# A change to a kernel

A Trainium2 kernel in Tile. Each change is traced through the code before it is run; then its result is given, and at the end why.

## The inputs

From the reference program:

~~~python
D_MODEL = 1024
BATCH = 1
SEQ = 512
DEPTH = 1
HEAD_DIM = 64
DSA_HEADS = 8
DIFF_HEADS = 4
DIFF_DIM = 64
IDX_HEADS = 8
IDX_DIM = 64
TOPK_MAX = 256
D_FF = 4 * D_MODEL
ROPE_THETA = 10000.0
EPS = 1e-6
Q_BLOCK = 128
NEG = -1e30
DSA_W = DSA_HEADS * HEAD_DIM
DIFF_W = DIFF_HEADS * 2 * DIFF_DIM
MIX_W = DSA_W + DIFF_W
IN_SIZES = (DSA_W, DSA_W, DSA_W,
            IDX_HEADS * IDX_DIM, IDX_DIM, IDX_HEADS,
            DIFF_W, DIFF_W, DIFF_W)
IN_COLS = int(sum(IN_SIZES))
SPLIT_POINTS = tuple(int(v) for v in np.cumsum(IN_SIZES)[:-1])
f32 = jnp.float32
N_HEADS_ATTN = 8
N_KV_HEADS = 2
HEAD_DIM_ATTN = 64
ATTN_GROUP = N_HEADS_ATTN // N_KV_HEADS
WINDOW = 128
ATTN_BLOCK = WINDOW
N_REL_BUCKETS = 32
REL_MAX_DISTANCE = 128
N_HEADS_MLSTM = 4
HEAD_DIM_MLSTM = 128
MLSTM_CHUNK = 64
CONV_WIDTH = 5
ATTN_Q_W = N_HEADS_ATTN * HEAD_DIM_ATTN
ATTN_KV_W = N_KV_HEADS * HEAD_DIM_ATTN
MLSTM_W = N_HEADS_MLSTM * HEAD_DIM_MLSTM
MLSTM_GATE_W = 2 * 2 * N_HEADS_MLSTM
def setup_inputs(seed=0):
    out = dict(first_inputs(seed))
    for name, value in second_inputs(seed + 1).items():
        if name != "x":
            out[name + "_2"] = value
    return out
def setup_inputs(seed=0):
    import zlib
    import numpy as np
    out = dict(_drawn_inputs(seed))
    spreads = {}
    factors = {'g_post_mix': 2.721,
     'g_pre_mlp': 2.857,
     'g_post_mlp': 2.903,
     'lambda_q1': 8.0,
     'norm1_g_2': 8.0,
     'attn_q_gain_2': 8.0,
     'attn_k_gain_2': 8.0,
     'attn_sink_2': 8.0,
     'rel_bias_table_2': 2.926,
     'mlstm_conv_b_2': 64.0,
     'mlstm_out_gain_2': 8.0,
     'merge_b_2': 8.0,
     'norm2_g_2': 4.714,
     'b_router_group_2': 5.27,
     'b_router_expert_2': 7.163}
    for name, (base, spread) in spreads.items():
        noise = np.random.default_rng([zlib.crc32(name.encode()), seed]).standard_normal(out[name].shape)
        drawn = base * np.exp(spread * noise) if base else spread * noise
        out[name] = __import__('jax').numpy.asarray(drawn.astype(out[name].dtype))
    for name, factor in factors.items():
        out[name] = (out[name] * factor).astype(out[name].dtype)
    return out
~~~

## The kernel

This version passes the check below. Parts that the changes do not touch are left out, as marked.

~~~python
import math
from contextlib import ExitStack
import numpy as np
import concourse.bass as bass
import concourse.tile as tile
from concourse import mybir
F32 = mybir.dt.float32
F32R = mybir.dt.float32r
BF16 = mybir.dt.bfloat16
I32 = mybir.dt.int32
U32 = mybir.dt.uint32
AF = mybir.ActivationFunctionType
ALU = mybir.AluOpType
AX = mybir.AxisListType
PSUM = bass.MemoryType.PSUM
DRAM = bass.MemoryType.DRAM
P = 128
S = 512
NT = S // P
D = 1024
KD = D // P
# ... lines 22 to 29 left out
C_LE = C_CAUST + 128
C_GE = C_LE + 128
C_LT = C_GE + 128
C_COS = C_LT + 128
C_SIN = C_COS + 256
C_IOTA = C_SIN + 256
# ... lines 36 to 42 stand in the diff
    j = np.arange(P)
    c[:, C_ID:C_ID + 128] = np.eye(P)
    c[:, C_CAUS:C_CAUS + 128] = np.where(j[None] <= p[:, None], 0.0, NEG)
    c[:, C_CAUST:C_CAUST + 128] = np.where(j[None] >= p[:, None], 0.0, NEG)
    c[:, C_LE:C_LE + 128] = p[:, None] <= j[None]
    c[:, C_GE:C_GE + 128] = p[:, None] >= j[None]
# ... lines 49 to 60 left out
            c[:, C_TOK + 2 * t + k] = 2 * (t * P + p) + k + 1
    rel = np.arange(512) - 255
    n = np.abs(rel)
    nf = np.maximum(n, 1).astype(f)
    large = 8 + (np.log(nf / f(8)).astype(f) / f(math.log(128 / 8)) * f(8)).astype(np.int32)
    large = np.minimum(large, 15)
# ... lines 67 to 72 stand in the diff
def tile_kernel(tc, I, out, dbg=None, stop=None):
    nc = tc.nc
    cst = I["cst"]
    root = ExitStack()
    const = root.enter_context(tc.tile_pool(name="const", bufs=1))
    small = root.enter_context(tc.tile_pool(name="small", bufs=4))
    wpool = tc.alloc_tile_pool(name="wpool", bufs=1)
    apool = tc.alloc_tile_pool(name="apool", bufs=1)
    hpool = tc.alloc_tile_pool(name="hpool", bufs=1, side="right")
    PS = {"pool": None, "lay": None}
    ident = const.tile([P, 128], F32, name="ident")
    nc.sync.dma_start(ident, cst[:, C_ID:C_ID + 128])
    mhalf = const.tile([P, 8], F32, name="mhalf")
    nc.gpsimd.memset(mhalf, -0.5)
    Ah = apool.tile([P, KD, S], F32R, name="Ah")
    Al = apool.tile([P, KD, S], F32R, name="Al")
    ctr = [0]
    def uid():
        ctr[0] += 1
        return ctr[0]
    def psum_layout(**lay):
        if PS["pool"] is not None:
            PS["pool"].release()
            PS["pool"] = None
        if lay:
            PS["pool"] = tc.alloc_tile_pool(name=f"ps{uid()}", bufs=1, space=PSUM, reuse_waits="tile")
            PS["lay"] = lay
    def bank(tag):
        return PS["pool"].tile([P, 512], F32, tag=tag, bufs=PS["lay"][tag], name=f"{tag}{uid()}")
    def mm3(ps, ah, al, bh, bl, first, last):
        nc.tensor.matmul(ps, ah, bh, start=first, stop=False)
        nc.tensor.matmul(ps, ah, bl, start=False, stop=False)
        nc.tensor.matmul(ps, al, bh, start=False, stop=last)
    def split(hi, lo, src, scale=None, lo_eng=nc.vector):
        if scale is None:
            nc.scalar.activation(hi, src, AF.Copy)
            return lo_eng.tensor_tensor(lo, src, hi.bitcast(F32), op=ALU.subtract)
        nc.scalar.activation(hi, src, AF.Copy, scale=scale)
        return nc.vector.scalar_tensor_tensor(lo, src, scale, hi.bitcast(F32), op0=ALU.mult, op1=ALU.subtract)
    WK = 2
    NRAW, NWS = 3, 12
    wload, lo_engine = [None], [nc.vector]
    def wunit(w2d, r0, cols, to=(wpool, "ws", NWS)):
        n = sum(c[1] for c in cols)
        raw = wpool.tile([P, WK, 512], F32, tag="raw", bufs=NRAW, name=f"raw{uid()}")
# ... lines 118 to 122 left out
        pool, tag, bufs = to
        hi = pool.tile([P, WK, 512], F32R, tag=tag, bufs=bufs, name=f"wh{uid()}")
        lo = pool.tile([P, WK, 512], F32R, tag=tag, bufs=bufs, name=f"wl{uid()}")
# ... lines 126 to 131 left out
    def lin_tok(A, w2d, cols, evac, KT=KD, r0=0, W=None):
        n = sum(c[1] for c in cols)
        W = W or weights(w2d, r0, KT, cols)
# ... lines 135 to 145 left out
    def lin_T(A, w2d, cols, evac, KT=KD, halves=None, W=None):
        nf = sum(c[1] for c in cols) // P
        W = W or weights(w2d, 0, KT, cols)
        def blk(ps, f, c0, c1, ks=range(KT)):
# ... lines 150 to 156 left out
        if halves:
            pss = [bank(tag) for tag in halves]
# ... lines 159 to 206 left out
    def transpose4(src, nblk=4):
        ps = bank("t")
# ... lines 209 to 225 left out
    def norm_to_A(xt, grow, t):
# ... lines 227 to 231 left out
        ss = small.tile([P, 1], F32, tag="ss", name=f"ss{uid()}")
        nc.vector.tensor_tensor(ss, s2[:, 0:1], s2[:, 1:2], op=ALU.add)
        rs = rstd(ss, 1, 1.0 / D)
        for c in range(2):
            cl = slice(c * 512, (c + 1) * 512)
# ... lines 237 to 249 left out
        if dbg is not None and name in dbg:
# ... lines 251 to 256 left out
    hp = nrm.enter_context(tc.tile_pool(name="nrm1", bufs=1))
    gv = hpool.tile([P, D], F32, tag="h", bufs=2, name="gv")[0:KD, 0:P]
# ... lines 259 to 261 left out
    xt, us = [], []
    cols_i = [(O_QI, 256), (O_KI, 72)]
    for t in range(NT):
        xt.append(hp.tile([P, D], F32, name=f"xt{t}"))
# ... lines 266 to 272 left out
    for t in range(NT):
        for half in range(2):
            ps = transpose4(xt[t][:, half * 512:(half + 1) * 512])
            for j in range(4):
                k = half * 4 + j
                split(Ah[:, k, t * P:(t + 1) * P], Al[:, k, t * P:(t + 1) * P], ps[:, j * P:(j + 1) * P],
                      scale=gx[:, k:k + 1])
    for t in range(NT):
        h = hpool.tile([P, D], F32, tag="h", bufs=2, name=f"h{uid()}")
        ss = small.tile([P, 1], F32, tag="ss", name=f"ss{uid()}")
        nc.scalar.activation(h, xt[t], AF.Square, accum_out=ss)
# ... lines 284 to 289 left out
    ap1 = att.enter_context(tc.tile_pool(name="att1", bufs=1, reuse_waits="tile"))
# ... lines 291 to 309 left out
    for i, nm in enumerate(("lambda_q1", "lambda_k1", "lambda_q2", "lambda_k2")):
# ... lines 311 to 314 left out
    nc.vector.tensor_reduce(ls, lp, axis=AX.X, op=ALU.add)
# ... lines 316 to 320 left out
    apA = spa.enter_context(tc.tile_pool(name="sparse", bufs=1, reuse_waits="tile"))
# ... lines 322 to 331 left out
        nc.vector.tensor_tensor(dst, t1, t2, op=ALU.add)
# ... lines 333 to 338 left out
    def ev_idx0(t, ps):
# ... lines 340 to 345 left out
        def post():
            tp = transpose4(r[:, 256:384], 1)
            cl = slice(t * P, (t + 1) * P)
# ... lines 349 to 354 left out
    def ev_rope(dst):
        def ev(t, ps):
            r = a2("r")
            rope(r.rearrange("p (h d) -> p h d", d=64), ps, t, 8)
            def post():
                tp = transpose4(r)
# ... lines 361 to 394 left out
    def softmax_scores(q, k, b, mask, scale, accum=None):
        n = (b + 1) * P
        ps = bank("s")
# ... lines 398 to 406 left out
        ps = transpose4(p, b + 1)
# ... lines 408 to 432 left out
        for kb in range(b + 1):
# ... lines 434 to 461 left out
    def d_pv(it, pT):
# ... lines 463 to 466 left out
        for kb in range(b + 1):
# ... lines 468 to 471 left out
        ss = small.tile([P, 4], F32, tag="ss4", name=f"ssd{b}")
# ... lines 473 to 480 left out
        ps = transpose4(m)
# ... lines 482 to 491 left out
    run(lin_tok(A, w_in, cols_i, ev_idx0, W=per_row(us)), lin_tok(A, w_in, [(O_QI + 256, 256)], ev_idx1),
        lin_tok(A, w_in, [(O_QA, 512)], ev_rope(qaT)))
# ... lines 494 to 506 left out
    xp = tc.alloc_tile_pool(name="xp", bufs=1, side="right", reuse_waits="tile")
    x1 = xp.tile([P, NT, D], F32, name="x1")
# ... lines 509 to 511 left out
    hp = nrm.enter_context(tc.tile_pool(name="nrm2", bufs=1, side="right", reuse_waits="tile"))
# ... lines 513 to 515 left out
        ss = small.tile([P, 1], F32, tag="ss", name=f"ss{uid()}")
        nc.vector.tensor_tensor(ss, st[:, 0, t:t + 1], st[:, 1, t:t + 1], op=ALU.add)
        rs = rstd(ss, 1, 1.0 / D)
        for c, (src, dst) in enumerate((y0, y1)):
# ... lines 520 to 527 left out
        W = [per_row([wunit(w_out, 512 + u * WK * P, [(c * 512, 512)], *([(hp, "wx", 4)] if c else []))
                      for u in range(2)]) for c in range(2)]
# ... lines 530 to 563 left out
    up = mlp.enter_context(tc.tile_pool(name="mlp", bufs=1, reuse_waits="tile"))
# ... lines 565 to 573 left out
    dram = root.enter_context(tc.tile_pool(name="dram", bufs=1, space=DRAM))
    y_d = dram.tile([2 * S, D], F32, name="y_d")
# ... lines 576 to 596 left out
    def lin_down(c, evac):
        cols = [(c * 512, 512)]
        ns = DFF // 512
        pss = [bank("mm") for _ in range(NT)]
# ... lines 601 to 605 left out
        for s in range(ns - 2):
            W = weights(w_down, s * 512, 4, cols)
# ... lines 608 to 614 left out
        W = weights(w_down, (ns - 2) * 512, 8, cols)
# ... lines 616 to 626 left out
        nc.scalar.activation(j, ps, AF.Square, accum_out=st[:, 0, t:t + 1])
# ... lines 628 to 630 left out
        nc.scalar.activation(y1, ps, AF.Square, accum_out=st[:, 1, t:t + 1])
# ... lines 632 to 654 left out
    tp2 = att.enter_context(tc.tile_pool(name="tmp2", bufs=1, reuse_waits="tile"))
    ap2 = att.enter_context(tc.tile_pool(name="att2", bufs=1, reuse_waits="tile"))
    def a2(nm):
        return tp2.tile([P, 512], F32, tag="a2", bufs=7, name=f"{nm}{uid()}")
    gq = tc.alloc_tile_pool(name="gq", bufs=1, side="right", reuse_waits="tile")
# ... lines 660 to 665 left out
    for i, nm in enumerate(("attn_q_gain_2", "attn_k_gain_2")):
        for k in range(2):
            nc.sync.dma_start(vrow[64 + i:65 + i, k * 64:(k + 1) * 64], I[nm])
    ps = bank("t")
# ... lines 670 to 683 left out
    ps = bank("t")
# ... lines 685 to 689 left out
    nc.sync.dma_start(toe_d, bass.AP(tensor=rel_d.tensor, offset=rel_d.offset + 127,
                                     ap=[[512, 8], [-1, P], [1, 384]]))
# ... lines 692 to 699 left out
    gv = gq.tile([P, NT, 2, 65], F32, name="gv")
    nc.gpsimd.memset(gv[:, :, :, 64:65], 1.0)
    def ev_gq(t, ps):
        r = a2("gq")
        nc.scalar.activation(r, ps, AF.Square)
        ss = small.tile([P, 8], F32, tag="ss8", name=f"ss8{uid()}")
# ... lines 706 to 712 left out
    def ev_gkv(t, ps):
# ... lines 714 to 716 left out
        ss = small.tile([P, 8], F32, tag="ss8", name=f"ss8{uid()}")
# ... lines 718 to 723 left out
        def post():
            tp = transpose4(r, 2)
            cl = slice(t * P, (t + 1) * P)
            split(gkh[:, :, cl], gkl[:, :, cl], tp[:, 0:256].rearrange("p (j t) -> p j t", t=P),
                  scale=vecs[:, 65:66])
# ... lines 729 to 748 left out
    gi = ap2.tile([P, 2, NT, 4], F32, name="gi")
# ... lines 750 to 775 left out
    nc.scalar.activation(fl(e_), fl(e_), AF.Exp, scale=-1.0)
# ... lines 777 to 794 left out
    B = [g32(f"B{i}") for i in range(4)]
# ... lines 796 to 807 left out
    cur = 0
    for k in range(7):
# ... lines 810 to 813 left out
        cur = 1 - cur
# ... lines 815 to 830 left out
    mr = g32("mr")
    nc.vector.tensor_tensor(fl(mr), fl(bcum), fl(mu), op=ALU.add)
# ... lines 833 to 869 left out
        ps = bank("s")
# ... lines 871 to 879 left out
    def g_tr(it, r):
        sm, k0, k1, w = r
        tp = transpose4(sm, k1 - k0 + 1)
# ... lines 883 to 888 left out
    def g_pv(it, r):
# ... lines 890 to 895 left out
        for kb in range(k0, k1 + 1):
# ... lines 897 to 910 left out
        if h % 2 == 1:
            tp = transpose4(gs["mt"])
# ... lines 913 to 927 left out
    def m_weights(h, r):
        for d in range(2):
# ... lines 930 to 937 left out
            for Sb in range(NT):
                kS = Sb if d == 0 else NT - 1 - Sb
                for T in (range(Sb, NT) if d == 0 else range(Sb + 1)):
                    src = rd if T == Sb else rp
                    nc.scalar.activation(w[:, wo(d, Sb, T):wo(d, Sb, T) + P], src[:, T * P:(T + 1) * P], AF.Exp,
                                         scale=-1.0, bias=B[abs(T - Sb)][:, d, kS, h:h + 1])
# ... lines 944 to 955 left out
    def m_values(h, wt):
        hh = a2("hh")
        ss = small.tile([P, NT], F32, tag="ss4", name=f"ssm{h}")
        mt = a2("mmt")
        for T in range(NT):
            num = bank("o").rearrange("p (d c) -> p d c", d=2)
            for d in range(2):
                srcs = list(range(T + 1)) if d == 0 else list(range(T, NT))
# ... lines 964 to 979 left out
        tp = transpose4(mt)
# ... lines 981 to 1008 left out
    xp = tc.alloc_tile_pool(name="xp2", bufs=1, side="right", reuse_waits="tile")
    x2 = xp.tile([P, NT, D], F32, name="x2")
    for t in range(NT):
        nc.sync.dma_start(x2[:, t, :], x1_d[t * P:(t + 1) * P, :])
# ... lines 1013 to 1022 left out
    split(yah, yal, yaT)
    split(ymh, yml, ymT)
    uh, ul = Ah, Al
    for c in range(2):
# ... lines 1027 to 1030 left out
        def ev_m(f, ps):
            nc.vector.scalar_tensor_tensor(g2[:, f, :], g2[:, f, :], 1.0, ps, op0=ALU.add, op1=ALU.mult)
            nc.vector.tensor_tensor(g1[:, f, :], g1[:, f, :], g2[:, f, :], op=ALU.add)
            split(uh[:, c * 4 + f, :], ul[:, c * 4 + f, :], g1[:, f, :], scale=0.5)
        run(lin_T((yah, yal), I["w_branch_attn_2"][0], [(c * 512, 512)], ev_a, KT=4))
        run(lin_T((ymh, yml), I["w_branch_mlstm_2"][0], [(c * 512, 512)], ev_m, KT=4))
# ... lines 1037 to 1046 stand in the diff
    psum_layout(mm=4, t=3, s=1)
    rt1 = tc.alloc_tile_pool(name="rt1", bufs=1, reuse_waits="tile")
    wr = rt1.tile([P, KD, 36], F32, name="wr")
    nc.sync.dma_start(wr[:, :, 0:4], I["w_router_group_2"][0].rearrange("(k p) g -> p k g", p=P))
    nc.sync.dma_start(wr[:, :, 4:36], I["w_router_expert_2"][0].rearrange("(k p) g -> p k g", p=P))
    nc.vector.tensor_tensor(wr, wr, gcol[:, :, None].to_broadcast([P, KD, 36]), op=ALU.mult)
# ... lines 1053 to 1055 left out
    g_n2 = load_row(rt1, I["norm2_g_2"], D, bufs=1)
    LG = rtp.tile([P, NT, 36], F32, name="LG")
    h_d = dram.tile([S, D], F32, name="h_d")
    s2 = rt1.tile([P, NT, 2], F32, name="s2")
    def ev_o(c):
        def ev(t, ps):
            xc = x2[:, t, c * 512:(c + 1) * 512]
# ... lines 1063 to 1065 left out
            def logits():
                lp_ = bank("s")
# ... lines 1068 to 1074 left out
            def post():
                tp = transpose4(xc)
                nc.scalar.activation(hT.rearrange("p j t -> p (j t)"), tp, AF.Copy)
# ... lines 1078 to 1081 left out
            ss = small.tile([P, 1], F32, tag="ss", name=f"ss{uid()}")
            nc.vector.tensor_tensor(ss, s2[:, t, 0:1], s2[:, t, 1:2], op=ALU.add)
            rs[t] = rstd(ss, 1, 1.0 / D)
            h = rt1.tile([P, D], F32, tag="h", bufs=2, name=f"h2_{t}")
            for c_ in range(2):
                cl = slice(c_ * 512, (c_ + 1) * 512)
                nc.vector.scalar_tensor_tensor(h[:, cl], x2[:, t, cl], rs[t], g_n2[:, cl], op0=ALU.mult, op1=ALU.mult)
            nc.gpsimd.dma_start(h_d[t * P:(t + 1) * P, :], h)
# ... lines 1090 to 1094 left out
    dump("x2", x2)
    if stop == "x2":
        for q in (rt1, apool, wpool, rawp, rtp, xp):
            q.release()
        psum_layout()
        root.close()
        return
    rt1.release()
    apool.release()
    wpool.release()
# ... lines 1105 to 1158 stand in the diff
    ltf = recw.rearrange("p q e -> p (q e)")[:, 0:128]
    nc.sync.dma_start(ltf, cst[:, C_LT:C_LT + 128])
    nc.vector.tensor_copy(ltb, ltf)
    nc.vector.memset(oneb, 1.0)
    tokc = rt("tokc", [8])
    nc.sync.dma_start(tokc, cst[:, C_TOK:C_TOK + 8])
    g4 = LG[:, :, 0:4]
    gm = rt("gm", [NT])
    nc.vector.tensor_reduce(gm, g4, axis=AX.X, op=ALU.max)
    gmb = gm[:, :, None].to_broadcast([P, NT, 4])
    oh4 = rt("oh4", [NT, 4])
    nc.vector.tensor_tensor(oh4, g4, gmb, op=ALU.is_equal)
    nc.vector.scalar_tensor_tensor(oh4, oh4, -1000.0, iota[:, None, 0:4].to_broadcast([P, NT, 4]),
                                   op0=ALU.mult, op1=ALU.add)
    gix = rt("gix", [NT])
    nc.vector.tensor_reduce(gix, oh4, axis=AX.X, op=ALU.min)
    nc.vector.tensor_tensor(oh4, oh4, gix[:, :, None].to_broadcast([P, NT, 4]), op=ALU.is_equal)
    esel = rt("esel", [NT, 8, 4])
    nc.vector.tensor_tensor(esel, LG[:, :, 4:36].rearrange("p t (g j) -> p t j g", g=4),
                            oh4[:, :, None, :].to_broadcast([P, NT, 8, 4]), op=ALU.mult)
    ein = rt("ein", [NT, 8])
    nc.vector.tensor_reduce(ein, esel, axis=AX.X, op=ALU.add)
    v8 = rt("v8", [NT, 8])
    i8 = rt("i8", [NT, 8], U32)
# ... lines 1183 to 1185 left out
    eid = rt("eid", [NT, 2])
    nc.vector.tensor_copy(eid, i8[:, :, 0:2])
    nc.vector.tensor_scalar(gix, gix, 1000.0, 8.0, op0=ALU.add, op1=ALU.mult)
    nc.vector.tensor_tensor(eid, eid, gix[:, :, None].to_broadcast([P, NT, 2]), op=ALU.add)
    ohe = rt("ohe", [2 * NT, NE])
    nc.vector.tensor_tensor(ohe, iota[:, None, 0:NE].to_broadcast([P, 2 * NT, NE]),
                            eid.rearrange("p t j -> p (t j)")[:, :, None].to_broadcast([P, 2 * NT, NE]),
                            op=ALU.is_equal)
    ohs = rt("ohs", [NT, NE], BF16)
    oh2 = ohe.rearrange("p (t j) e -> p t j e", j=2)
    nc.vector.tensor_tensor(ohs, oh2[:, :, 0, :], oh2[:, :, 1, :], op=ALU.add)
    pps = bank("s")
    for t in range(NT + 1):
        dst = pps[:, t * NE:(t + 1) * NE]
        for u in range(t):
            nc.tensor.matmul(dst, oneb, ohs[:, u, :], start=u == 0, stop=t == NT and u == NT - 1)
        if t < NT:
            nc.tensor.matmul(dst, ltb, ohs[:, t, :], start=t == 0, stop=True)
    prod = recw
    for t in range(NT):
        nc.vector.tensor_tensor(prod[:, 2 * t:2 * t + 2, :], ohe[:, 2 * t:2 * t + 2, :],
                                pps[:, None, t * NE:(t + 1) * NE].to_broadcast([P, 2, NE]), op=ALU.mult)
    pj = rt("pj", [2 * NT])
    nc.vector.tensor_reduce(pj, prod, axis=AX.X, op=ALU.add)
    rec = rt("rec", [2 * NT, NE], F32R)
# ... lines 1211 to 1217 stand in the diff
        pg = rt("pg", [NT])
        nc.vector.tensor_reduce(pg, gex, axis=AX.X, op=ALU.add)
        nc.vector.reciprocal(pg, pg)
        e2 = rt("e2", [NT])
        nc.vector.tensor_tensor(e2, v8[:, :, 1], v8[:, :, 0], op=ALU.subtract)
        nc.scalar.activation(e2, e2, AF.Exp)
        den = rt("den", [NT])
        nc.vector.tensor_scalar(den, e2, 1.0, None, op0=ALU.add)
        nc.vector.reciprocal(den, den)
        nc.vector.tensor_tensor(wgt[:, :, 0], den, pg, op=ALU.mult)
        nc.vector.tensor_tensor(wgt[:, :, 1], wgt[:, :, 0], e2, op=ALU.mult)
# ... lines 1229 to 1382 stand in the diff
        add_direct(t)
    mo.close()
    rawp.release()
    ps_moe.close()
    ovs = ExitStack()
    op = ovs.enter_context(tc.tile_pool(name="ov", bufs=1, reuse_waits="tile"))
    ops = ovs.enter_context(tc.tile_pool(name="ov_ps", bufs=1, space=PSUM))
# ... lines 1390 to 1397 stand in the diff
        with tc.For_i(0, NE, 1) as i:
            idx = op.tile([P, 2], I32, tag="idx", name=f"idx{blk}")
            wv = op.tile([P, 1], F32, tag="wv", name=f"wv{blk}")
            for k in range(2):
                nc.sync.dma_start(idx[:, k:k + 1], tb_i[k][bass.ds(i, 1), :].rearrange("o p -> p o"))
# ... lines 1403 to 1409 stand in the diff
                tp = ops.tile([P, 512], F32, tag="tr", name=f"otp{blk}{half}")
                for j in range(4):
                    nc.tensor.transpose(tp[:, j * P:(j + 1) * P], xv[:, half * 4 + j, :], ident)
                nc.vector.tensor_copy(xT[:, half * 4:half * 4 + 4, :].rearrange("p j s -> p (j s)"), tp)
            gu = []
            for nm, w_ in (("g", wg_d), ("u", wu_d)):
                w = op.tile([P, KD, 512], F32, tag="w" + nm, name=f"ow{nm}{blk}")
                nc.sync.dma_start(w, w_[bass.ds(i, 1)].rearrange("o (p j) f -> p (o j) f", j=KD))
                ps = ops.tile([P, 512], F32, tag="p" + nm, name=f"op{nm}{blk}")
                for j in range(KD):
                    nc.tensor.matmul(ps, xT[:, j, :], w[:, j, :], start=j == 0, stop=j == KD - 1)
                gu.append(ps)
            a_ = op.tile([P, 512], F32, tag="act", name=f"oact{blk}")
            nc.scalar.activation(a_, gu[0], AF.Silu)
            nc.vector.tensor_tensor(a_, a_, gu[1], op=ALU.mult)
            tp = ops.tile([P, 512], F32, tag="tr", name=f"oat{blk}")
            av = a_.rearrange("s (p j) -> s j p", j=4)
            for j in range(4):
                nc.tensor.transpose(tp[:, j * P:(j + 1) * P], av[:, j, :], ident)
            aT = op.tile([P, 4, P], F32, tag="aT", name=f"oaT{blk}")
            nc.vector.tensor_copy(aT.rearrange("p j s -> p (j s)"), tp)
            w = op.tile([P, 4, D], F32, tag="wd", name=f"owd{blk}")
            nc.sync.dma_start(w, wd_d[bass.ds(i, 1)].rearrange("o (p j) d -> p (o j) d", j=4))
            ys = op.tile([P, D], F32, tag="ys", name=f"oys{blk}")
            for dh in range(2):
                ps = ops.tile([P, 512], F32, tag=f"py{dh}", name=f"opy{blk}{dh}")
# ... lines 1436 to 1442 stand in the diff
        overflow(1)
        with tc.If(most > 2 * P):
            overflow(2)
            with tc.If(most > 3 * P):
                overflow(3)
        for t in range(NT):
            yt = op.tile([P, 2048], F32, tag="yt", bufs=2, name=f"yt{uid()}")
            nc.sync.dma_start(yt, y_d[2 * t * P:2 * (t + 1) * P, :].rearrange("(p j) d -> p (j d)", j=2))
            for k in range(2):
                nc.vector.tensor_tensor(x2[:, t, :], x2[:, t, :], yt[:, k * D:(k + 1) * D], op=ALU.add)
            nc.sync.dma_start(out[0, t * P:(t + 1) * P, :], x2[:, t, :])
    ovs.close()
    rtp.release()
# ... lines 1456 to 1463 left out
def kernel(**inputs):
# ... lines 1465 to 1468 left out
    for name in _INS:
        a = np.ascontiguousarray(inputs[name])
        arrays[f"in_{name}_dram"] = a
        args[name] = nc.dram_tensor(f"in_{name}_dram", a.shape, mybir.dt.from_np(a.dtype), kind="ExternalInput").ap()
    c = constants()
    arrays["in_cst_dram"] = c
    args["cst"] = nc.dram_tensor("in_cst_dram", c.shape, F32, kind="ExternalInput").ap()
    out = nc.dram_tensor("out_0_dram", (1, S, D), F32, kind="ExternalOutput").ap()
# ... lines 1477 to 1480 left out
~~~

## The check

Each version is built for the chip and then run in the instruction-level simulator with its race detector on. The run must end, and the outputs must be finite and agree with the reference within bounds. A version can fail by a data race, a semaphore race, a deadlock, NaN or inf, wrong values, a read of memory that it has not written, or a refusal by the build. The simulator fills memory that was never written with NaN and refuses most reads of bytes that still belong to an earlier tile. Tile gives a tile its slot at its first write; tiles of one tag take their slots in the order in which the code first writes them, while other ready work may be reordered; a deadlock over slots is found when the kernel is built. The race detector takes semaphore waits and drains, with what follows from them, as order. Queue order serves between TensorE's matmuls and transposes, except in the row-tile case below; on another engine it does not order a compute instruction's write after an earlier compute instruction's read, whatever the distance. It also counts as data races, when nothing orders them, two engines on one PSUM bank and 32-partition quadrant, reads included; two matmuls from different row tiles of one tiling mode into one bank and quadrant; and two Pool instructions in which different Q7 cores both read or both write the same 16 partitions, the cores being counted from each operand's start partition. A wait on an engine's compute instruction covers its earlier compute instructions. Most reads of SBUF or PSUM bytes last written under another tensor's name are refused, padding included.

## Change 1, to the kernel above

~~~diff
--- before.py
+++ after.py
@@ -36,7 +36,9 @@
 C_TOK = C_IOTA + 128
 C_BUCK = C_TOK + 8
 C_REL = C_BUCK + 512
-C_END = C_REL + 512
+C_IO64 = C_REL + 512
+C_HALF = C_IO64 + 128
+C_END = C_HALF + 1
 def constants():
     c = np.zeros((P, C_END), np.float32)
     p = np.arange(P)
@@ -67,6 +69,8 @@
     buck = np.where(rel > 0, 16, 0) + np.where(n < 8, n, large)
     c[:32, C_BUCK:C_BUCK + 512] = buck[None] == np.arange(32)[:, None]
     c[:, C_REL:C_REL + 512] = np.where(n <= 128, 0.0, NEG)[None]
+    c[:, C_IO64:C_IO64 + 128] = j[None] % 64
+    c[:, C_HALF] = p // 64
     return c
 def row_bcast(ap, off, n, parts=P):
     return bass.AP(tensor=ap.tensor, offset=ap.offset + off, ap=[[0, parts], [1, n]])
@@ -1037,10 +1041,9 @@
     br.release()
     yp.release()
     NE = 32
-    NEAR = 9
-    LOOK = 2
-    UNITS = 13
-    RING = 10
+    SLOTS = 64
+    NEAR = 4
+    RING = 9
     DIRECT = 2
     rtp = tc.alloc_tile_pool(name="rt", bufs=1, side="right", reuse_waits="tile")
     rawp = tc.alloc_tile_pool(name="rawp", bufs=1, side="right", reuse_waits="tile")
@@ -1105,54 +1108,43 @@
     mo = ExitStack()
     mp = mo.enter_context(tc.tile_pool(name="moe", bufs=1, reuse_waits="tile"))
     wg_d, wu_d, wd_d = I["w_expert_gate_2"][0], I["w_expert_up_2"][0], I["w_expert_down_2"][0]
-    nu, nh, cur = [0], [0], [None]
-    ahead, raws, loads, splits = [], [], [], []
-    def fetch(src):
-        q = nu[0] if nu[0] < UNITS else (nu[0] - UNITS) % RING
-        nu[0] += 1
-        pool, tag, bufs = (rawp, "near", NEAR) if q < NEAR else (mp, "mraw", UNITS - NEAR)
-        raw = pool.tile([P, 2048], F32, tag=tag, bufs=bufs, name=f"mr{uid()}")
-        loads.append(nc.sync.dma_start(raw, src))
+    nf = [0]
+    loads = []
+    def fetch(srcs):
+        q = nf[0] % RING
+        nf[0] += 1
+        pool, tag, bufs = (rawp, "near", NEAR) if q < NEAR else (mp, "far", RING - NEAR)
+        raw = pool.tile([P, 4096], F32, tag=tag, bufs=bufs, name=f"mr{uid()}")
+        for i, src in enumerate(srcs):
+            loads.append(nc.sync.dma_start(raw[:, i * 2048:(i + 1) * 2048], src))
         return raw
-    def split_half(lo_eng=None):
-        if nh[0] % 2 == 0:
-            cur[0] = raws.pop(0) if raws else fetch(srcs.pop(0))
-        src = cur[0][:, nh[0] % 2 * 1024:(nh[0] % 2 + 1) * 1024]
-        nh[0] += 1
-        hi = mp.tile([P, 1024], F32R, tag="mw", bufs=8, name=f"mh{uid()}")
-        lo = mp.tile([P, 1024], F32R, tag="mw", bufs=8, name=f"ml{uid()}")
-        if lo_eng is None:
-            splits.append(split(hi, lo, src))
-        else:
-            for k in range(2):
-                cl = slice(k * 512, (k + 1) * 512)
-                nc.scalar.activation(hi[:, cl], src[:, cl], AF.Copy)
-                lo_eng.tensor_tensor(lo[:, cl], src[:, cl], hi[:, cl].bitcast(F32), op=ALU.subtract)
-        ahead.append((hi, lo))
-    def half():
-        if raws or srcs or nh[0] % 2:
-            split_half()
-        return ahead.pop(0)
-    def expert_w(e, w_):
-        wv = w_[e].rearrange("(p j) f -> p (j f)", j=KD)
-        return [wv[:, s * 2048:(s + 1) * 2048] for s in range(2)]
-    def expert_d(e):
-        wv = wd_d[e].rearrange("(p j) d -> p (j d)", j=4)
-        return [wv[:, s * 2048:(s + 1) * 2048] for s in range(2)]
-    srcs = expert_w(0, wg_d)
-    for e in range(NE + 1):
-        srcs += expert_w(e, wu_d) if e < NE else []
-        srcs += expert_d(e - 1) if e else []
-        srcs += expert_w(e + 1, wg_d) if e + 1 < NE else []
-    raws += [fetch(srcs.pop(0)) for _ in range(8)]
-    xsb = [mp.tile([P, D], F32, name="xs0")]
-    xT = {0: [mp.tile([P, KD, P], F32R, tag=f"x{v}", bufs=2, name=f"x{v}0") for v in "hl"]}
+    def src_gu(e, h):
+        return [w_[e].rearrange("(h p j) f -> h p (j f)", h=2, j=4)[h] for w_ in (wg_d, wu_d)]
+    def src_d(e):
+        return [wd_d[e].rearrange("(h p j) d -> h p (j d)", h=2, j=2)[h] for h in range(2)]
+    seq = list(range(NE))[::-1]
+    plan = []
+    for i in range(NE + 1):
+        if i < NE:
+            plan += [src_gu(seq[i], 0), src_gu(seq[i], 1)]
+        if i:
+            plan.append(src_d(seq[i - 1]))
+    ready = [fetch(plan.pop(0)) for _ in range(NEAR)]
+    xsb = [mp.tile([P, 512], F32, name="xs0")]
     nc.gpsimd.memset(xsb[0], 0.0)
-    raws += [fetch(srcs.pop(0)) for _ in range(4)]
+    ready += [fetch(plan.pop(0)) for _ in range(RING - NEAR)]
+    def unit():
+        if not ready:
+            ready.append(fetch(plan.pop(0)))
+        return ready.pop(0)
     def rt(nm, shape, dt=F32):
         return rtp.tile([P] + list(shape), dt, name=nm)
     iota = rt("iota", [128])
     nc.sync.dma_start(iota, cst[:, C_IOTA:C_IOTA + 128])
+    io64 = rt("io64", [128])
+    nc.sync.dma_start(io64, cst[:, C_IO64:C_IO64 + 128])
+    hp_ = rt("half", [1])
+    nc.sync.dma_start(hp_, cst[:, C_HALF:C_HALF + 1])
     ltb = rt("ltb", [128], BF16)
     oneb = rt("oneb", [128], BF16)
     recw = rt("recw", [2 * NT, NE])
@@ -1211,7 +1203,9 @@
     nc.vector.tensor_tensor(rec, ohe, tokc[:, :, None].to_broadcast([P, 2 * NT, NE]), op=ALU.mult)
     wgt = rt("wgt", [NT, 2])
     cmaxi = rt("cmaxi", [1], I32)
+    cnti = rt("cnti", [NE], I32)
     def weigh():
+        nc.vector.tensor_copy(cnti, pps[:, NT * NE:(NT + 1) * NE])
         gex = rt("gex", [NT, 4])
         nc.vector.tensor_tensor(gex, g4, gmb, op=ALU.subtract)
         nc.scalar.activation(gex, gex, AF.Exp)
@@ -1229,154 +1223,194 @@
         cmax = rt("cmax", [1])
         nc.vector.tensor_reduce(cmax, pps[:, NT * NE:(NT + 1) * NE], axis=AX.X, op=ALU.max)
         nc.vector.tensor_copy(cmaxi, cmax)
-    def slot_table(pool, tps_, blk, nm, ohp):
+        nc.vector.tensor_tensor(recw, ohe, wgt.rearrange("p t j -> p (t j)")[:, :, None].to_broadcast(
+            [P, 2 * NT, NE]), op=ALU.mult)
+    def onehots(ohp, base, io):
         oh = []
         for q in range(2 * NT):
             oh.append(ohp[:, q, :])
-            nc.vector.tensor_scalar(oh[q], iota, float(blk * P), pj[:, q:q + 1], op0=ALU.add, op1=ALU.is_equal)
-            nc.tensor.matmul(tps_[:, 0:NE], oh[q], rec[:, q], start=q == 0, stop=q == 2 * NT - 1)
+            nc.vector.tensor_scalar(oh[q], io, float(base), pj[:, q:q + 1], op0=ALU.add, op1=ALU.is_equal)
+        return oh
+    def slot_rows(pool, ps, oh, nm):
+        for q in range(2 * NT):
+            nc.tensor.matmul(ps, oh[q], rec[:, q], start=q == 0, stop=q == 2 * NT - 1)
         orf = pool.tile([P, NE], F32, name=f"orf{nm}")
-        nc.vector.tensor_scalar(orf, tps_[:, 0:NE], 0.0, 100001.0, op0=ALU.is_equal, op1=ALU.mult)
-        nc.vector.scalar_tensor_tensor(orf, tps_[:, 0:NE], -1.0, orf, op0=ALU.add, op1=ALU.add)
+        nc.vector.tensor_scalar(orf, ps, 0.0, 100001.0, op0=ALU.is_equal, op1=ALU.mult)
+        nc.vector.scalar_tensor_tensor(orf, ps, -1.0, orf, op0=ALU.add, op1=ALU.add)
         ori = pool.tile([P, NE], I32, name=f"ori{nm}")
         nc.vector.tensor_copy(ori, orf)
         tki = pool.tile([P, NE], I32, name=f"tki{nm}")
         last = nc.vector.tensor_scalar(tki, ori, 1, None, op0=ALU.arith_shift_right)
+        return orf, ori, tki, last
+    def slot_weights(pool, ps, oh, nm):
         wsl = pool.tile([P, NE], F32, name=f"wsl{nm}")
-        with tc.issue_after(last.ins):
-            if blk == 0:
-                weigh()
-                nc.vector.tensor_tensor(recw, ohe, wgt.rearrange("p t j -> p (t j)")[:, :, None].to_broadcast(
-                    [P, 2 * NT, NE]), op=ALU.mult)
-            for q in range(2 * NT):
-                nc.tensor.matmul(tps_[:, NE:2 * NE], oh[q].bitcast(F32), recw[:, q], start=q == 0,
-                                 stop=q == 2 * NT - 1)
-            nc.vector.tensor_copy(wsl, tps_[:, NE:2 * NE])
-        return tki, ori, wsl, last
-    for _ in range(LOOK):
-        split_half(nc.gpsimd)
-    tki, ori, wsl, routed = slot_table(rtp, bank("t"), 0, "m",
-                                       mp.tile([P, 2 * NT, P], F32R, tag="ys", bufs=3, name="ohp"))
-    if dbg is not None and "tki" in dbg:
-        nc.sync.dma_start(dbg["tki"], tki)
-        nc.sync.dma_start(dbg["ori"], ori)
-        nc.sync.dma_start(dbg["wsl"], wsl)
+        for q in range(2 * NT):
+            nc.tensor.matmul(ps, oh[q].bitcast(F32), recw[:, q], start=q == 0, stop=q == 2 * NT - 1)
+        nc.vector.tensor_copy(wsl, ps)
+        return wsl
+    def by_halves(nm, rows):
+        r = rt(nm, [NE], I32)
+        return r, nc.vector.tensor_scalar(r, rows, 2.0, hp_[:, 0:1], op0=ALU.mult, op1=ALU.add)
+    gi_, si_, wsl, tkf = [], [], [], []
+    tps_ = bank("t")
+    for blk in range(2):
+        oh = onehots(mp.tile([P, 2 * NT, P], F32R, tag="ohp", bufs=1, name=f"ohp{blk}"), blk * SLOTS, io64)
+        orf, _, tki, _ = slot_rows(rtp, tps_[:, blk * NE:(blk + 1) * NE], oh, f"m{blk}")
+        g_, last = by_halves(f"gi{blk}", tki)
+        if blk == 0:
+            routed = last
+            tail_ = tc.issue_after(last.ins)
+            tail_.__enter__()
+            weigh()
+        gi_.append(g_)
+        tkf.append(tki)
+        si_.append(by_halves(f"si{blk}", orf)[0])
+        wsl.append(slot_weights(rtp, tps_[:, (2 + blk) * NE:(3 + blk) * NE], oh, f"m{blk}"))
+    tail_.__exit__(None, None, None)
     psum_layout()
     ps_moe = ExitStack()
-    gu_ps = ps_moe.enter_context(tc.tile_pool(name="gu_ps", bufs=3, space=PSUM))
+    gu_ps = ps_moe.enter_context(tc.tile_pool(name="gu_ps", bufs=2, space=PSUM))
     yy_ps = ps_moe.enter_context(tc.tile_pool(name="yy_ps", bufs=2, space=PSUM))
+    b1_ps = ps_moe.enter_context(tc.tile_pool(name="b1_ps", bufs=1, space=PSUM))
     tr_ps = ps_moe.enter_context(tc.tile_pool(name="tr_ps", bufs=3, space=PSUM))
-    def gather(xs, idx):
-        return nc.gpsimd.indirect_dma_start(out=xs, out_offset=None, in_=h_d[:, :],
+    h_h = h_d.rearrange("s (h d) -> (s h) d", h=2)
+    y_h = y_d.rearrange("s (h d) -> (s h) d", h=2)
+    def gather(xs, idx, src=h_h):
+        n = src.shape[0]
+        return nc.gpsimd.indirect_dma_start(out=xs, out_offset=None, in_=src,
                                      in_offset=bass.IndirectOffsetOnAxis(ap=idx, axis=0),
-                                     bounds_check=S - 1, oob_is_err=False)
-    def scatter(ys, idx):
-        nc.gpsimd.indirect_dma_start(out=y_d[:, :], out_offset=bass.IndirectOffsetOnAxis(ap=idx, axis=0),
-                                     in_=ys, in_offset=None, bounds_check=2 * S - 1, oob_is_err=False)
-    def expert_x(e):
-        xs = xsb[e % 3]
-        xh, xl = xT.pop(e, None) or [mp.tile([P, KD, P], F32R, tag=f"x{v}", bufs=2, name=f"x{v}{e}") for v in "hl"]
-        xv = xs.rearrange("s (p j) -> s j p", j=KD)
-        for half in range(2):
-            tp = tr_ps.tile([P, 512], F32, tag="tr", name=f"xt{uid()}")
-            for j in range(4):
-                nc.tensor.transpose(tp[:, j * P:(j + 1) * P], xv[:, half * 4 + j, :], ident)
-            split(xh[:, half * 4:half * 4 + 4, :].rearrange("p j s -> p (j s)"),
-                  xl[:, half * 4:half * 4 + 4, :].rearrange("p j s -> p (j s)"), tp)
-        return xh, xl
-    def expert_mm(xh, xl):
-        ps = gu_ps.tile([P, 512], F32, tag="gu", name=f"gu{uid()}")
-        for k in range(KD):
-            if k % 2 == 0:
-                hi, lo = half()
-            cl = slice(k % 2 * 512, (k % 2 + 1) * 512)
-            mm3(ps, xh[:, k, :], xl[:, k, :], hi[:, cl], lo[:, cl], k == 0, k == KD - 1)
-        return ps
-    def expert_act(e, g, u):
-        a_ = mp.tile([P, 512], F32, tag="act", bufs=1, name=f"act{e}")
-        nc.scalar.activation(a_, g, AF.Silu)
-        nc.vector.tensor_tensor(a_, a_, u, op=ALU.mult)
+                                     bounds_check=n - 1, oob_is_err=False)
+    def scatter(ys, idx, dst=y_h):
+        n = dst.shape[0]
+        nc.gpsimd.indirect_dma_start(out=dst, out_offset=bass.IndirectOffsetOnAxis(ap=idx, axis=0),
+                                     in_=ys, in_offset=None, bounds_check=n - 1, oob_is_err=False)
+    def tr_bank(nm):
+        return tr_ps.tile([P, 512], F32, tag="tr", name=f"{nm}{uid()}")
+    def expert_x(xs, blk=""):
+        xv = xs.rearrange("s (p j) -> s j p", j=4)
+        tp = tr_bank("xt")
+        for j in range(4):
+            nc.tensor.transpose(tp[:, j * P:(j + 1) * P], xv[:, j, :], ident)
+        xT = mp.tile([P, 4, P], F32, tag=f"xT{blk}", bufs=1 if blk else 2, name=f"xT{blk}{uid()}")
+        nc.vector.tensor_copy(xT.rearrange("p j s -> p (j s)"), tp)
+        return xT
+    def gu_half(ps, xT, W, h):
+        wv = W.rearrange("p (w j f) -> p w j f", w=2, j=4)
+        for j in range(4):
+            for c in range(2):
+                nc.tensor.matmul(ps[c * 64:(c + 1) * 64, :].rearrange("s (w f) -> s w f", w=2),
+                                 xT[:, j, h * 64:(h + 1) * 64], wv[:, :, j, c * 256:(c + 1) * 256],
+                                 start=h == 0 and j == 0, stop=h == 1 and j == 3)
+    def expert_act(ps, blk=""):
+        a_ = mp.tile([P, 256], F32, tag=f"act{blk}", bufs=1 if blk else 2, name=f"act{blk}{uid()}")
+        nc.scalar.activation(a_, ps[:, 0:256], AF.Silu)
+        nc.vector.tensor_tensor(a_, a_, ps[:, 256:512], op=ALU.mult)
         return a_
-    def expert_aT(e, a_):
-        tp = tr_ps.tile([P, 512], F32, tag="tr", name=f"at{uid()}")
-        av = a_.rearrange("s (p j) -> s j p", j=4)
-        for j in range(4):
+    def expert_aT(a_, blk=""):
+        tp = tr_bank("at")
+        av = a_.rearrange("s (p j) -> s j p", j=2)
+        for j in range(2):
             nc.tensor.transpose(tp[:, j * P:(j + 1) * P], av[:, j, :], ident)
-        ah = mp.tile([P, 512], F32R, tag="ah", bufs=1, name=f"ah{e}")
-        al = mp.tile([P, 512], F32R, tag="al", bufs=1, name=f"al{e}")
-        split(ah, al, tp)
-        return ah, al
-    def expert_out(e, ah, al):
-        yps = [yy_ps.tile([P, 512], F32, tag="yy", name=f"yy{uid()}") for _ in range(2)]
-        for j in range(4):
-            hi, lo = half()
-            for dh in range(2):
-                cl = slice(dh * 512, (dh + 1) * 512)
-                mm3(yps[dh], ah[:, j * P:(j + 1) * P], al[:, j * P:(j + 1) * P], hi[:, cl], lo[:, cl], j == 0, j == 3)
-        if e < NE - DIRECT:
-            ys = mp.tile([P, D], F32, tag="ys", bufs=3, name=f"ys{e}")
-            for dh in range(2):
-                nc.scalar.activation(ys[:, dh * 512:(dh + 1) * 512], yps[dh], AF.Copy, scale=wsl[:, e:e + 1])
-            scatter(ys, ori[:, e:e + 1])
-            return
-        yy = mp.tile([P, 2, D], F32R, tag="mraw", bufs=UNITS - NEAR, name=f"yy{e}")
-        for dh in range(2):
-            cl = slice(dh * 512, (dh + 1) * 512)
-            split(yy[:, 0, cl], yy[:, 1, cl], yps[dh], scale=wsl[:, e:e + 1])
-        direct.append((yy[:, 0, :], yy[:, 1, :]))
+        aT = mp.tile([P, 2, P], F32, tag=f"aT{blk}", bufs=1 if blk else 2, name=f"aT{blk}{uid()}")
+        nc.scalar.activation(aT.rearrange("p j s -> p (j s)"), tp[:, 0:256], AF.Copy)
+        return aT
+    def expert_down(ps, aT, W):
+        wv = W.rearrange("p (h j d) -> p h j d", h=2, j=2)
+        for h in range(2):
+            for j in range(2):
+                for c in range(2):
+                    nc.tensor.matmul(ps[c * 64:(c + 1) * 64, :], aT[:, j, h * 64:(h + 1) * 64],
+                                     wv[:, h, j, c * 512:(c + 1) * 512], start=h + j == 0, stop=h + j == 2)
     direct, own = [], []
     def owners(e):
-        o = xsb[(NE - 3) % 3].bitcast(F32R)[:, (e - NE + DIRECT) * S:(e - NE + DIRECT + 1) * S]
-        tkf = small.tile([P, 1], F32, tag="ss", name=f"tkf{e}")
-        nc.vector.tensor_copy(tkf, tki[:, e:e + 1])
+        o = owned[:, len(own) * S:(len(own) + 1) * S]
+        tf = small.tile([P, 1], F32, tag="ss", name=f"tkf{e}")
+        nc.vector.tensor_copy(tf, tkf[0][:, e:e + 1])
         for t in range(NT):
-            nc.vector.tensor_scalar(o[:, t * P:(t + 1) * P], iota, float(t * P), tkf, op0=ALU.add, op1=ALU.is_equal)
+            nc.vector.tensor_scalar(o[:, t * P:(t + 1) * P], iota, float(t * P), tf, op0=ALU.add, op1=ALU.is_equal)
         own.append(o)
+    def expert_y(e, ps, blk, to_y_d):
+        ys = mp.tile([P, 512], F32, tag="ys", bufs=4, name=f"ys{uid()}")
+        nc.scalar.activation(ys, ps, AF.Copy, scale=wsl[blk][:, e:e + 1])
+        if to_y_d:
+            scatter(ys, si_[blk][:, e:e + 1])
+        else:
+            direct.append(ys)
     def add_y(t):
-        yt = rawp.tile([P, 2048], F32, tag="near", bufs=NEAR, name=f"yt{uid()}")
+        yt = rawp.tile([P, 4096], F32, tag="near", bufs=NEAR, name=f"yt{uid()}")[:, 0:2048]
         with tc.issue_after(loads[-1].ins):
             nc.sync.dma_start(yt, y_d[2 * t * P:2 * (t + 1) * P, :].rearrange("(p j) d -> p (j d)", j=2))
-        with tc.issue_after(splits[-1].ins):
-            for cl, eng in ((slice(0, 640), nc.vector), (slice(640, D), nc.gpsimd)):
-                for k in range(2):
-                    eng.tensor_tensor(x2[:, t, cl], x2[:, t, cl], yt[:, k * D:(k + 1) * D][:, cl], op=ALU.add)
+        for cl, eng in ((slice(0, 640), nc.vector), (slice(640, D), nc.gpsimd)):
+            for k in range(2):
+                eng.tensor_tensor(x2[:, t, cl], x2[:, t, cl], yt[:, k * D:(k + 1) * D][:, cl], op=ALU.add)
     def add_direct(t):
-        for dh in range(2):
-            cl = slice(dh * 512, (dh + 1) * 512)
-            ps = tr_ps.tile([P, 512], F32, tag="tr", name=f"dr{uid()}")
-            n = 2 * DIRECT
-            for i in range(n):
-                nc.tensor.matmul(ps, own[i // 2][:, t * P:(t + 1) * P], direct[i // 2][i % 2][:, cl],
-                                 start=i == 0, stop=i == n - 1)
-            nc.vector.tensor_tensor(x2[:, t, cl], x2[:, t, cl], ps, op=ALU.add)
+        pss = [tr_bank("dr") for _ in range(2)]
+        for i in range(DIRECT):
+            for h in range(2):
+                hs = slice(h * 64, (h + 1) * 64)
+                nc.tensor.matmul(pss[h], own[i][hs, t * P:(t + 1) * P], direct[i][hs, :],
+                                 start=i == 0, stop=i == DIRECT - 1)
+        for h in range(2):
+            cl = slice(h * 512, (h + 1) * 512)
+            nc.vector.tensor_tensor(x2[:, t, cl], x2[:, t, cl], pss[h], op=ALU.add)
         nc.sync.dma_start(out[0, t * P:(t + 1) * P, :], x2[:, t, :])
-    a_ = aT = None
+    x1b = [mp.tile([P, 512], F32, name=f"xb{i}") for i in range(2)]
     with tc.issue_after(routed.ins):
-        first = gather(xsb[0], tki[:, 0:1])
+        first = gather(xsb[0], gi_[0][:, seq[0]:seq[0] + 1])
         with tc.issue_after(first.ins):
             for i in (1, 2):
-                xsb.append(mp.tile([P, D], F32, name=f"xs{i}"))
+                xsb.append(mp.tile([P, 512], F32, name=f"xs{i}"))
                 nc.gpsimd.memset(xsb[i], 0.0)
-                gather(xsb[i], tki[:, i:i + 1])
-        x = expert_x(0)
-        g = expert_mm(*x)
-    for e in range(NE + 1):
-        if e + 3 < NE:
-            gather(xsb[e % 3], tki[:, e + 3:e + 4])
-        if e:
-            aT = expert_aT(e - 1, a_)
-        if e < NE:
-            u = expert_mm(*x)
-            a_ = expert_act(e, g, u)
-        if e + 1 < NE:
-            x = expert_x(e + 1)
-        if e:
-            expert_out(e - 1, *aT)
-        if e + 1 < NE:
-            g = expert_mm(*x)
-        if e == NE - DIRECT - 1:
-            owners(NE - 2)
-            owners(NE - 1)
+                gather(xsb[i], gi_[0][:, seq[i]:seq[i] + 1])
+            for i in range(2):
+                nc.gpsimd.memset(x1b[i], 0.0)
+                gather(x1b[i], gi_[1][:, seq[i]:seq[i] + 1])
+        xT = expert_x(xsb[0])
+    gather(xsb[0], gi_[0][:, seq[3]:seq[3] + 1])
+    cnt, act, act1 = {}, {}, {}
+    for i in range(NE + 1):
+        e = seq[i] if i < NE else None
+        f = seq[i - 1] if i else None
+        if i < NE:
+            cnt[i] = nc.values_load(cnti[0:1, e:e + 1], min_val=0, max_val=S)
+            W = [unit()]
+            ps = gu_ps.tile([P, 512], F32, tag="gu", name=f"gu{e}")
+            gu_half(ps, xT, W[0], 0)
+        if i:
+            aT = expert_aT(act.pop(i - 1))
+        if i < NE:
+            x0 = xT
+            if i + 1 < NE:
+                xT = expert_x(xsb[(i + 1) % 3])
+                if i + 4 <= NE - 1:
+                    gather(xsb[(i + 1) % 3], gi_[0][:, seq[i + 4]:seq[i + 4] + 1])
+            W.append(unit())
+            gu_half(ps, x0, W[1], 1)
+            act[i] = expert_act(ps)
+            act1[i] = mp.tile([P, 256], F32, tag="act1", bufs=2, name=f"act1_{e}")
+            with tc.If(cnt[i] > SLOTS):
+                x1 = expert_x(x1b[i % 2], "1")
+                ps1 = b1_ps.tile([P, 512], F32, tag="b1", name=f"gv{e}")
+                for h in range(2):
+                    gu_half(ps1, x1, W[h], h)
+                nc.scalar.activation(act1[i], ps1[:, 0:256], AF.Silu)
+                nc.vector.tensor_tensor(act1[i], act1[i], ps1[:, 256:512], op=ALU.mult)
+            if i + 2 < NE:
+                gather(x1b[i % 2], gi_[1][:, seq[i + 2]:seq[i + 2] + 1])
+        if i:
+            W = unit()
+            ps = yy_ps.tile([P, 512], F32, tag="yy", name=f"yy{f}")
+            expert_down(ps, aT, W)
+            expert_y(f, ps, 0, i - 1 < NE - DIRECT)
+            with tc.If(cnt[i - 1] > SLOTS):
+                aT1 = expert_aT(act1[i - 1], "1")
+                ps1 = b1_ps.tile([P, 512], F32, tag="b1", name=f"yv{f}")
+                expert_down(ps1, aT1, W)
+                expert_y(f, ps1, 1, True)
+        if i == NE - DIRECT - 1:
+            owned = mp.tile([P, DIRECT * S], F32, tag="ohp", bufs=1, name="owned")
+            for k in range(NE - DIRECT, NE):
+                owners(seq[k])
     for t in range(NT):
         add_y(t)
     for t in range(NT):
@@ -1390,8 +1424,10 @@
     tb_i = dram.tile([2, NE, P], I32, name="tb_i")
     tb_w = dram.tile([NE, P], F32, name="tb_w")
     def overflow(blk):
-        tk, orr, ws_, _ = slot_table(op, ops.tile([P, 512], F32, tag="tr", name=f"tb{blk}"), blk, f"o{blk}",
-                                op.tile([P, 2 * NT, P], F32R, tag="ohp", name=f"ohp{blk}"))
+        tb = ops.tile([P, 512], F32, tag="tr", name=f"tb{blk}")
+        oh = onehots(op.tile([P, 2 * NT, P], F32R, tag="ohp", name=f"ohp{blk}"), blk * P, iota)
+        _, orr, tk, _ = slot_rows(op, tb[:, 0:NE], oh, f"o{blk}")
+        ws_ = slot_weights(op, tb[:, NE:2 * NE], oh, f"o{blk}")
         nc.sync.dma_start(tb_i[0].rearrange("e p -> p e"), tk)
         nc.sync.dma_start(tb_i[1].rearrange("e p -> p e"), orr)
         nc.sync.dma_start(tb_w.rearrange("e p -> p e"), ws_)
@@ -1403,7 +1439,7 @@
             nc.sync.dma_start(wv, tb_w[bass.ds(i, 1), :].rearrange("o p -> p o"))
             xs = op.tile([P, D], F32, tag="xs", name=f"oxs{blk}")
             nc.vector.memset(xs, 0.0)
-            gather(xs, idx[:, 0:1])
+            gather(xs, idx[:, 0:1], h_d[:, :])
             xT = op.tile([P, KD, P], F32, tag="xT", name=f"oxT{blk}")
             xv = xs.rearrange("s (p j) -> s j p", j=KD)
             for half in range(2):
@@ -1436,7 +1472,7 @@
                 for j in range(4):
                     nc.tensor.matmul(ps, aT[:, j, :], w[:, j, dh * 512:(dh + 1) * 512], start=j == 0, stop=j == 3)
                 nc.scalar.activation(ys[:, dh * 512:(dh + 1) * 512], ps, AF.Copy, scale=wv)
-            scatter(ys, idx[:, 1:2])
+            scatter(ys, idx[:, 1:2], y_d[:, :])
     most = nc.values_load(cmaxi[0:1, 0:1], min_val=0, max_val=S)
     with tc.If(most > P):
         clear_y(op)
~~~

### Trace

1. The diff, hunk by hunk.
- Constants: `C_IO64` (128 columns, `j % 64`) and `C_HALF` (one column, `p // 64`).
- `SLOTS = 64`, `NEAR = 4`, `RING = 9`; `LOOK` and `UNITS` go.
- Weight staging: `fetch` loads [P,4096] F32 units in tags `near` (4) and `far` (5); the hi/lo splits go. New tiles `io64`, `half`, and smaller `xs0`.
- `weigh` also writes `cnti`, then `recw`.
- Routing: `onehots`, `slot_rows`, `slot_weights`, `by_halves`, for two blocks of 64 slots in one bank `tps_`.
- PSUM pools: gu 2, yy 2, b1 1, tr 3.
- Experts: half-row gather and scatter, fp32 matmuls into partition halves, `tc.If(cnt > SLOTS)` for the second block, new `owners` and `add_direct`.
- Overflow: calls adapted to the new helpers, with `h_d` and `y_d` whole rows.

2. Slot layout. `io64` gives column s and column s+64 the same slot, so after `slot_rows` partition p carries the token of slot p%64. `gi = tki*2 + half` indexes `h_h`, 1024 rows of 512. Token 511, half 1 gives 1023, equal to `bounds_check=n - 1`. An empty slot has `orf` = 100001-1 = 100000, `tki` = 50000 and `gi` >= 100000, so it is skipped. `si = orf*2 + half` reaches 2*1023+1 = 2047, the last row of `y_h`; empty slots give 200000. These values are exact in fp32. Block 1 adds 64, so the two blocks cover slots 0 to 127 and `most > P` with `overflow(1)` starts at 128. No gap.

3. Does contraction agree with the weights? `xv` uses "s (p j)", j=4, so partition p of `xT[:, j]` is feature 4p+j of a half. `src_gu` is "(h p j) f", the same index plus h*512. The lhsT slice `h*64:(h+1)*64` picks that half's 64 slots. `wv[:, :, j, c*256:...]` is [P,2,256], N = 512, and the output is [64,2,256], one bank. Partition c*64+s then holds gate columns c*256.. in 0:256 and up columns in 256:512. `expert_act` multiplies matching columns. In `expert_aT`, f' = 2p+j; in `src_d`, f = h*256+2p+j with lhsT columns h*64... Output partition c*64+s holds d half c of slot s, matching `si`. The layout is consistent.

4. Accumulation flags. For c=0 the output is partitions 0-63, for c=1 64-127: different quadrants. The Trainium skill's PSUM page gives `first_mm` the bank times the written quadrants, so the second start does not clear the first half's bits. For `gu_half` start is h=0,j=0 and stop h=1,j=3; between the halves other PE work goes to tr or yy banks. In `expert_down`, h+j is 0,1,1,2: one start and one stop per half. Both column tiles use all 128 rows, so no row-tile conflict.

5. Can groups in `tps_` interleave? Four groups share a bank: columns 0:32, 64:96, 32:64, 96:128. A start in one while another is open would lose a sum. Block 1's one-hots reuse tag `ohp` with one buffer, so they wait for block 0's weight matmuls. Within block 1, weights q=0 could be ready while rows q=1 still waits for `oh[1]`; however same-bank TensorE pairs of one tensor are kept in queue order, which is code order: rows q=0..7, then weights. Closed.

6. `add_direct` has K=64 operands at partitions 0 and 64, hence two row tiles. `pss[h]` puts h=0 and h=1 in different tr banks. With three banks, t=0 takes two, and a later t may bring a bank from row tile 0 to row tile 64. Between those stands `nc.vector.tensor_tensor(..., pss[h])`; the new tile waits for that read, which waited for the PE. Ordered. `own[i]` and `direct[i]` start at the same partition and are both F32. `owners` matches `tkf[0]`; 50000 never equals a token. `owners` runs at i=29 for `seq[30]`, `seq[31]`; `direct` is appended at i=31 and 32, in the same order.

7. Unit order and ring. `plan`: gu0 (0,1); gu1 (2,3), d0 (4); gu2 (5,6), d1 (7); gu3 (8,9), d2 (10). The loop draws two gu units, then one d unit: the same order. Unit 9 returns to near slot 0, whose unit 0 was last read in iteration 0, its `If` included. A middle unit, 45, is q=0 again after 36. The total is 96; units 94 and 95 are q=4,5 in `far`, and the four `yt` tiles reuse `near` after units 90-93. Only `[:, 0:2048]` is written and read. No slot cycle.

8. `xsb` rotation: starts 0,1,2, then `seq[3]` into xs0 after `expert_x(xsb[0])`. i=0 reads xs1 and gathers seq[4] there; i=1 reads xs2 and gathers seq[5]; i=2 reads xs0 = seq[3]. At i=27 seq[31] goes into xs1 (28%3) and i=30 reads xs1 (31%3). `x1b[i%2]` is read in the `If` and refilled with seq[i+2]. All five tiles get a memset before their first gather, so skipped rows are finite.

9. Tiles across `If`. `act1[i]` is made outside, first written inside the first `If`, and read in the second one an iteration later. Is it read unwritten? Both conditions are the same `cnt[i] > SLOTS` from `cnti[0:1, e]`, so the read happens only if the write did. Two buffers hold act1[i] and act1[i-1]. `x1`, `aT1` and `ps1` live inside one `If`. `W` stays live through the `If` that reads it. `ys` has 4 buffers: at the end two direct tiles and up to two conditional ones, 4 in all. No cycle.

10. `cnti` is written in `weigh` from `pps[:, NT*NE:]`, the totals of the `oneb` matmuls and equal on every partition; `values_load` bounds 0 to 512 hold. `recw` is rewritten after `prod` was reduced and `ltf` copied. `issue_after(last.ins)` binds only later Vector instructions to an earlier one; no backward edge.

11. Space. PSUM: 2+2+1+3 = 8 banks. SBUF KiB per partition, old: near 72, mraw 32, mw 32, x 16, xs 12, ys 12, act 2, ah/al 4 = 182. New: near 64, far 80, xT 4+2, xs 6, xb 4, ohp 4, ys 8, act 2, act1 2, aT 2+1 = 179. The new routing tiles add about 2 KiB at most. No growth of note.

12. Operands. `tensor_scalar(r, rows, 2.0, hp_[:, 0:1])` has an immediate and a pointer scalar, all in SBUF. GpSimd touches only SBUF. `y_d` rows not scattered to are still read by `add_y`; who zeroes them is in left-out lines, and the direct experts already relied on the same need. Weight products are now plain fp32, so precision does not fall.

13. Overflow: `onehots(..., blk * P, iota)` with `_, orr, tk, _` returns ori and tki in the right places, and the `h_d` and `y_d` views restore whole-row indexing with bounds 511 and 1023.

14. Weighing: no fault was found. The riskiest new access is the read of `act1[i - 1]` in the second `If`, closed by the identical `cnt` condition; next is the two-row-tile `add_direct`, closed within one t by `pss[h]` in separate banks and, where a later t reuses a bank, by the Vector read of `pss[h]` that the new tile waits for. What remains open is how the builder handles a tile that spans two `If` blocks. The forecast is a pass.

Verdict before the run: it passes the check (chance of passing: 77 in 100).

### Result

The version passed the check. It also gave the right result on a Trainium2 chip.

## Why change 1 passed

A near version was refused by the build:

~~~text
ValueError: Not enough space for pool "moe" with 123 kb per partition, max_allocated=0 in MemoryType.SB. There was 116.84375 kb per partition left
  Pool allocated at kernel.py:1109
  line 1512, in kernel: tile_kernel(tc, args, out)
  line 1491, in tile_kernel: root.close()
~~~

From that version to this one:

~~~diff
--- before.py
+++ after.py
@@ -1255,5 +1255,5 @@
     tps_ = bank("t")
     for blk in range(2):
-        oh = onehots(mp.tile([P, 2 * NT, P], F32R, tag="ohp", bufs=2, name=f"ohp{blk}"), blk * SLOTS, io64)
+        oh = onehots(mp.tile([P, 2 * NT, P], F32R, tag="ohp", bufs=1, name=f"ohp{blk}"), blk * SLOTS, io64)
         orf, _, tki, _ = slot_rows(rtp, tps_[:, blk * NE:(blk + 1) * NE], oh, f"m{blk}")
         g_, last = by_halves(f"gi{blk}", tki)
@@ -1324,5 +1324,5 @@
     direct, own = [], []
     def owners(e):
-        o = mp.tile([P, S], F32, name=f"own{e}")
+        o = owned[:, len(own) * S:(len(own) + 1) * S]
         tf = small.tile([P, 1], F32, tag="ss", name=f"tkf{e}")
         nc.vector.tensor_copy(tf, tkf[0][:, e:e + 1])
@@ -1367,4 +1367,5 @@
                 gather(x1b[i], gi_[1][:, seq[i]:seq[i] + 1])
         xT = expert_x(xsb[0])
+    gather(xsb[0], gi_[0][:, seq[3]:seq[3] + 1])
     cnt, act, act1 = {}, {}, {}
     for i in range(NE + 1):
@@ -1408,4 +1409,5 @@
                 expert_y(f, ps1, 1, True)
         if i == NE - DIRECT - 1:
+            owned = mp.tile([P, DIRECT * S], F32, tag="ohp", bufs=1, name="owned")
             for k in range(NE - DIRECT, NE):
                 owners(seq[k])
~~~

The change could most easily have broken on SBUF space, in pool `moe`. In the passing version its tiles come, per partition, to:
- `far`: 5 × 16 = 80 KiB
- `xs0` to `xs2`: 6
- `xb0`, `xb1`: 4
- `ohp`: 4
- `xT`: 4, and `xT1`: 2
- `act`: 2, and `act1`: 2
- `aT`: 2, and `aT1`: 1
- `ys`: 8

The total is 115 KiB. The near version had `bufs=2` on `ohp`, 4 KiB more, and `o = mp.tile([P, S], F32, name=f"own{e}")` for two experts, two tiles of 2 KiB. That makes 123, the figure in the message, against 116.84375 left.

The passing version keeps one `ohp` buffer and takes `owned` from the same tag: `DIRECT * S` fp32 is 4096 bytes, exactly the one-hot tile's size. It fits with 1.84 KiB to spare, if the space left is the same. The rule comes from the message: the pool must fit what is left.

Sharing that slot is sound because the one-hots are last read by the slot matmuls, before the expert loop, and Tile orders the later write.

The near version also lacks `gather(xsb[0], gi_[0][:, seq[3]:seq[3] + 1])`. Expert `seq[3]` would have used `seq[0]`'s rows, giving likely wrong values; not run.

The trace in hindsight. The forecast was right. Step 11 comes nearest to the deciding point: its 182 and 179 KiB recount correctly, but they add `near`, which is in `rawp`. Alone, `moe` rose from 110 to 115 while `rawp` fell from 72 to 64, and the 1.84 KiB margin was not reached. Step 5 has the single `ohp` buffer, though not `owned` sharing it. Step 8 correctly traces the `seq[3]` gather. Step 12 leaves the zeroing of `y_d` to left-out lines, and its precision claim is not proved by the pass, which shows only that the outputs stayed within bounds. The result also settles the doubt over `act1` spanning two `If` blocks, which step 14 left open.

To carry over. When a change re-divides staging pools, total each pool by itself in KiB, counting every tag times its `bufs` and every separately named tile. Set that total against the space left for the pool: a sum over all pools alone does not give the margin of the one that grew.
